# A change to a kernel

A Trainium2 kernel in raw Bass. Each change is traced through the code before it is run; then its result is given, and at the end why.

## The inputs

From the reference program:

~~~python
D_MODEL = 1024
BATCH = 1
SEQ = 512
DEPTH = 2
HEAD_DIM = 64
N_GROUP_HEADS = 4
GROUP_WIDTH = N_GROUP_HEADS * HEAD_DIM
MIX_WIDTH = 4 * GROUP_WIDTH
MLA_Q_RANK = 256
MLA_KV_RANK = 128
MLA_NOPE = 64
MLA_ROPE = 32
MLA_V = 64
SWA_KV_HEADS = 2
SWA_WINDOW = 128
IDX_HEADS = 8
IDX_DIM = 32
DSA_TOPK = 256
FOX_HEADS = 4
D_FF = 4 * D_MODEL
ROPE_THETA = 10000.0
Q_BLOCK = 128
EPS = 1e-6
IN_SPLITS = (
    MLA_Q_RANK, MLA_KV_RANK, MLA_ROPE,
    GROUP_WIDTH, SWA_KV_HEADS * HEAD_DIM, SWA_KV_HEADS * HEAD_DIM,
    GROUP_WIDTH, GROUP_WIDTH, GROUP_WIDTH, IDX_HEADS * IDX_DIM, IDX_DIM, IDX_HEADS,
    GROUP_WIDTH, GROUP_WIDTH, GROUP_WIDTH, FOX_HEADS,
)
IN_WIDTH = sum(IN_SPLITS)
DEPTH_2 = 1
HEADS_PER_GROUP = 8
ATTN_GROUPS = ((128, 1), (512, 4), (2048, 16))
N_GROUPS = len(ATTN_GROUPS)
N_ATTN_HEADS = N_GROUPS * HEADS_PER_GROUP
ATTN_WIDTH = HEADS_PER_GROUP * HEAD_DIM
QKV_WIDTH = N_GROUPS * 3 * ATTN_WIDTH
BLOCK = 128
POOL_WINDOWS = (2, 4, 8, 16)
def setup_inputs(seed=0):
    out = dict(first_inputs(seed))
    for name, value in second_inputs(seed + 1).items():
        if name != "x":
            out[name + "_2"] = value
    return out
def setup_inputs(seed=0):
    import zlib
    import numpy as np
    out = dict(_drawn_inputs(seed))
    spreads = {}
    factors = {'mla_q_norm': 8.0,
     'mla_kv_norm': 6.039,
     'swa_sinks': 8.0,
     'fox_b_f': 2.867,
     'norm_g_2': 3.683,
     'b_ada_2': 8.0,
     'pool_scale_2': 3.308}
    for name, (base, spread) in spreads.items():
        noise = np.random.default_rng([zlib.crc32(name.encode()), seed]).standard_normal(out[name].shape)
        drawn = base * np.exp(spread * noise) if base else spread * noise
        out[name] = __import__('jax').numpy.asarray(drawn.astype(out[name].dtype))
    for name, factor in factors.items():
        out[name] = (out[name] * factor).astype(out[name].dtype)
    return out
~~~

## The kernel

This version passes the check below. Parts that the changes do not touch are left out, as marked.

~~~python
from contextlib import ExitStack
import itertools
import math
import numpy as np
import concourse.bass as bass
from concourse import mybir
F32 = mybir.dt.float32
F32R = mybir.dt.float32r
BF16 = mybir.dt.bfloat16
ALU = mybir.AluOpType
ACT = mybir.ActivationFunctionType
AX = mybir.AxisListType
P = 128
D_MODEL = 1024
SEQ = 512
DEPTH = 2
TT = SEQ // P
KT = D_MODEL // P
# ... lines 19 to 21 left out
HEADS = 4
HD = 64
# ... lines 24 to 27 left out
NEG = -1e30
# ... lines 29 to 39 left out
HALF_K = KT // 2
RAW_SLOTS = 4
SPLIT_SLOTS = 2
JOB_IDX, JOB_A, JOB_B, JOB_C, JOB_D, JOB_V = range(6)
# ... lines 44 to 46 left out
FFN_JOB = OUT_JOB + 2
FFN_GROUPS = 4
GROUP_JOBS = 4
LAYER_JOBS = FFN_JOB + FFN_GROUPS * GROUP_JOBS
LAYER_UNITS = TT * LAYER_JOBS
# ... lines 52 to 55 left out
LAYER_TR = TR_NORM2 + KT
# ... lines 57 to 68 left out
    at, pt = qk_units(0), {}
# ... lines 70 to 79 left out
QK_NO, PT_NO, LAYER_TURNS = number_turns()
# ... lines 81 to 86 left out
SIDE = ([("L",)] + [("U", t) for t in range(TT)] + [("K",)]
# ... lines 88 to 94 left out
    at = {}
# ... lines 96 to 112 left out
def spread(first, end, count):
    return {pos: (pos - first + 1) * count // (end - first) - (pos - first) * count // (end - first)
            for pos in range(first, end)}
HOSTED = {JOB_IDX: {}, JOB_A: {18: 3, 21: 1, 25: 1, 29: 1},
# ... lines 117 to 120 left out
LAYER_SC = NB + NI
LAYER_OV = NI
EARLY_ROUNDS = 2 * ROUNDS
EARLY_STEPS = side_steps(1, NS + 1)
# ... lines 125 to 132 left out
def mask_tables():
    i, j = np.arange(P)[:, None], np.arange(P)[None, :]
    before = np.where(j > i, 0.0, NEG)
# ... lines 136 to 138 left out
B2_GROUPS = (1, 2, 0)
# ... lines 140 to 145 left out
PACK = B2_H * HD + 2 * B2_H
POOL_WINDOWS = (2, 4, 8, 16)
PAD = 16
D_ATTN = B2_H * HD
COL_QKV = 0
COL_Z = 3 * 3 * D_ATTN
COL_U = COL_Z + D_ATTN
COL_ZP = COL_U + 512
# ... lines 154 to 160 stand in the diff
ADA_TILES = KT // FFN_GROUPS
ADA_PARTS = 3 * ADA_TILES
UNIT0 = DEPTH * LAYER_UNITS
# ... lines 164 to 166 left out
SC0 = DEPTH * LAYER_SC
OV0 = DEPTH * LAYER_OV
TOTAL_PIECES = PIECE0 + 2 * (OUT2 + 2)
assert TOTAL_PIECES % RAW_SLOTS == 0
def unit2(job):
    return UNIT0 + TT * job + TT * max(0, job - BRANCH if job < OUT2 else 2)
def piece2(job):
    return PIECE0 + 2 * job
def items2(g):
    if g:
        return [(g, m, 0, 4, 1) for m in range(TT)]
    return [(g, m, 2 * a, 2, 2 if m else 1) for m in range(TT) for a in range(2)]
ITEMS2 = {g: items2(g) for g in B2_GROUPS}
# ... lines 180 to 187 stand in the diff
        step = dil if g < 2 else STRIDE
        for u in range(SKEW):
            n = (2 * P - 1 - u) * step
            if n < 0 or n % dil or n // dil > win // dil:
                hot[NUM_BUCKETS, g, u] = 1.0
                continue
# ... lines 194 to 216 left out
UNITS_CREDIT, PAIR_CREDIT, IDX_CREDIT = TT, 2, 4
# ... lines 218 to 220 left out
        self.eng, self.sem, self.n = eng, sem, 0
    def done(self, ins):
        self.n += 1
        ins.then_inc(self.sem, 1)
        self.eng.wait_ge(self.sem, self.n)
# ... lines 226 to 228 left out
class Room:
    def __init__(self, nc, at):
        self.nc, self.at = nc, at
    def place(self, name, shape, dt=F32):
        t = self.nc.alloc_sbuf_tensor_at(name, shape, dt, offset=self.at)
        self.at += -(-(2 if dt == BF16 else 4) * math.prod(shape[1:]) // 32) * 32
        return t
def build(nc, A, out):
    ctx = ExitStack()
    with ctx:
        def sem(name):
            return ctx.enter_context(nc.semaphore(name))
# ... lines 241 to 249 left out
        X = base.place("X", [P, TT, D_MODEL])
# ... lines 251 to 253 left out
        masks = base.place("masks", [P, 5 * P])
        window, causal, upto = masks[:, 0:2 * P], masks[:, P:2 * P], masks[:, 2 * P:3 * P]
        ones, ident = masks[:, 3 * P:4 * P], masks[:, 4 * P:5 * P]
# ... lines 257 to 271 left out
        room = Room(nc, hT_at)
        h_hi, h_lo = room.place("h_hi", [P, KT, SEQ], F32R), room.place("h_lo", [P, KT, SEQ], F32R)
        free_at = room.at
        room = Room(nc, hT_at)
# ... lines 276 to 279 left out
        room = Room(nc, free_at)
# ... lines 281 to 315 left out
        room = Room(nc, xn_at)
# ... lines 317 to 321 left out
        w_ada = Room(nc, free_at).place("w_ada", [P, ADA_TILES, 3 * D_MODEL])
        room = Room(nc, free_at)
        xn2 = room.place("xn2", [P, TT, D_MODEL])
        room = Room(nc, room.at + 8 * D_MODEL)
# ... lines 326 to 344 stand in the diff
        mod_b, mod = room.place("mod_b", [P, 2 * KT]), room.place("mod", [P, 2 * KT])
        norm_col, pool_gain = room.place("norm_col", [P, KT]), room.place("pool_gain", [P, 4])
        halves = room.place("halves", [P, 2, 2, TT])
        var2, root2, rstd2, newton2 = (room.place(n, [P, 2, TT]) for n in ("var2", "root2", "rstd2", "newton2"))
        inv_count = room.place("inv_count", [P, len(POOL_WINDOWS), PAD])
        head_max, head_neg, head_sum = (
            room.place(n, [P, 3, TT, B2_H]) for n in ("head_max", "head_neg", "head_sum"))
        best, part_a, part_b = (room.place(n, [P, TT, B2_H]) for n in ("best", "part_a", "part_b"))
        G = ctx.enter_context(nc.psum_tensor("G", [P, 4, 512], F32))
        S = ctx.enter_context(nc.psum_tensor("S", [P, 4, 512], F32))
# ... lines 355 to 362 left out
        bank_filled, bank_drained = sem("bank_filled"), sem("bank_drained")
        tr_filled, tr_drained = sem("tr_filled"), sem("tr_drained")
# ... lines 365 to 369 left out
        small_filled, small_drained = sem("small_filled"), sem("small_drained")
        idx_filled, idx_drained = sem("idx_filled"), sem("idx_drained")
        score_filled, score_drained = sem("score_filled"), sem("score_drained")
        o_filled, o_drained = sem("o_filled"), sem("o_drained")
# ... lines 374 to 389 left out
        mod_filled, mod_taken, scaled_ready = sem("mod_filled"), sem("mod_taken"), sem("scaled_ready")
        half_squared, xn2_ready = sem("half_squared"), sem("xn2_ready")
        x_added = sem("x_added")
        x_scaled, hot_loaded, pool_w_loaded = sem("x_scaled"), sem("hot_loaded"), sem("pool_w_loaded")
# ... lines 394 to 405 stand in the diff
                c0 = {Z_JOB: COL_Z, U_JOB: COL_U, ZP_JOB: COL_ZP, GATE_JOBS: COL_GA, GATE_JOBS + 1: COL_GA + 512,
                      GATE_JOBS + 2: COL_GP, GATE_JOBS + 3: COL_GP + 512}[job]
                w, k0 = A["w_in_2"], half * HALF_K
            elif job < OUT2:
                w, c0, k0 = A["w_pool_br_2"] if half else A["w_attn_br_2"], 512 * (job - BRANCH), 0
# ... lines 411 to 416 left out
        def second_params(sp):
            sp.wait_ge(tr_drained, TR0 + PAIR_CREDIT)
# ... lines 419 to 426 left out
            ):
                sp.dma_start(dst, src, allow_slow_non_contiguous=True).then_inc(b2_loaded, 16)
        def second_loads(sp):
            for job in range(OUT2 + 2):
# ... lines 431 to 434 left out
                if job == QKV:
                    sp.wait_ge(xn2_ready, TT)
                    sp.wait_ge(skew_saved, 16)
# ... lines 438 to 458 stand in the diff
            return v.rearrange("p (n w) -> p n w", w=P if g else 2 * P)
        def second_scalar(act, split_high, square_sums, square_roots):
            def ahead(job, half):
                c = 2 * (job + 1) + half
                s = c % RAW_SLOTS
                act.wait_ge(raw_loaded[s], DEPTH * LAYER_LOADS[s] + 16 * (c // RAW_SLOTS + 1))
                if half:
                    act.wait_ge(bank_filled, unit2(job + 1))
                elif BRANCH <= job < OUT2:
                    act.wait_ge(bank_filled, unit2(job) + TT)
# ... lines 469 to 478 stand in the diff
                    act.wait_ge(scaled_ready, TT * half + t + 1)
                    for n, rows in enumerate((xn2, X)):
                        k = 2 * (TT * half + t) + n
                        if k >= 2:
                            act.wait_ge(half_squared, k - 1)
                        act.activation(h_full[:, n, :], rows[:, t, at], ACT.Square,
                                       accum_out=halves[:, half, n, t:t + 1]).then_inc(half_squared, 1)
# ... lines 486 to 488 left out
            for k in range(KT):
                act.wait_ge(tr_filled, TR2_NORM + k + 1)
                if k >= 2:
# ... lines 492 to 537 stand in the diff
                ahead(job, 1)
            for j in range(2):
                at = slice(512 * j, 512 * j + 512)
                for t in range(TT):
                    act.wait_ge(x_added, TT * j + t + 1)
                    act.activation(xn2[:, t, at], X[:, t, at], ACT.Square, accum_out=halves[:, j, 0, t:t + 1]
# ... lines 544 to 547 left out
        def second_vector(dve, step, root, normal_rows):
            def mean_square(t):
# ... lines 550 to 552 left out
                dve.tensor_scalar(var[:, one], sumsq[:, one], 1.0 / D_MODEL, EPS, ALU.mult, ALU.add).then_inc(var_ready, 1)
# ... lines 554 to 579 left out
            for k in range(KT):
                dve.wait_ge(full_ready, k + 1)
                step.done(dve.tensor_copy(h_hi[:, k, :], h_full[:, k % 2, :]))
                dve.tensor_tensor(h_lo[:, k, :], h_full[:, k % 2, :], h_hi[:, k, :].bitcast(F32),
                                  ALU.subtract).then_inc(tr_drained, 1)
            def row_maxima(g, i):
                it = item_base(g) + i
                _, m, tile0, tiles, blocks = ITEMS2[g][i]
                dve.wait_ge(score_filled, SC0 + it + 1)
# ... lines 589 to 595 left out
                ins.then_inc(score_drained, 1)
                dve.wait_ge(score_drained, SC0 + it + 1 + PAIR_CREDIT)
                for e in range(2):
                    heads = slice(2 * tile0 + e, 2 * (tile0 + tiles) + e - 1, 2)
                    ins = dve.tensor_reduce(head_max[:, g, m, heads], own(g, by_tile(g, prob2[:, it % 2, e, :]), blocks),
                                            AX.X, ALU.max)
                step.done(ins)
# ... lines 603 to 624 stand in the diff
            def combine(no, m_a, d_a, m_b, d_b, last):
                step.done(dve.tensor_tensor(best[:], m_a, m_b, ALU.max))
                dve.tensor_tensor(part_a[:], m_a, best[:], ALU.subtract)
                dve.tensor_tensor(part_b[:], m_b, best[:], ALU.subtract).then_inc(combine_max, 1)
                dve.wait_ge(combine_exp, no)
# ... lines 630 to 637 left out
                else:
                    dve.tensor_copy(sum_a[:, :, om], best[:])
                for rows, part in ((sum_a, part_a), (sum_b, part_b)):
                    for t in range(TT):
                        ins = dve.tensor_tensor(heads_of(rows[:, t, ov]), heads_of(rows[:, t, ov]),
# ... lines 643 to 710 stand in the diff
            dve.engine_nop().then_inc(split_ready, 1)
# ... lines 712 to 722 stand in the diff
                    step.done(dve.tensor_tensor(a, a, b, ALU.add))
                    two_parts(h_hi[:, 4 * e + t, :], h_lo[:, 4 * e + t, :], a).then_inc(split_ready, 1)
            for j in range(2):
                for t in range(TT):
                    dve.wait_ge(bank_filled, unit2(OUT2 + j) + t + 1)
                    n, at = t % 2, slice(512 * j, 512 * j + 512)
                    tmp = win[:, n, PAD:]
                    dve.tensor_tensor(tmp, G[:, t, :], gate_row[:, at], ALU.mult).then_inc(bank_drained, 1)
                    dve.wait_ge(bank_drained, unit2(OUT2 + j) + t + 1 + UNITS_CREDIT)
                    dve.tensor_tensor(X[:, t, at], X[:, t, at], tmp, ALU.add).then_inc(x_added, 1)
# ... lines 733 to 740 left out
        def second_tensor(pe, three, product, in_rows, in_columns, turn_rows, turn_unit):
            def all_drained(job):
                pe.wait_ge(bank_drained, unit2(job) + UNITS_CREDIT)
# ... lines 744 to 751 left out
            ins.then_inc(mod_filled, 1)
            pe.wait_ge(tr_drained, TR2_NORM + PAIR_CREDIT)
            pe.wait_ge(mod_ready, 1)
            for t in range(TT):
                pe.wait_ge(xn2_ready, t + 1)
                for k in range(HALF_K):
                    if t == 0 and k == 1:
                        pe.wait_ge(mod_taken, 1)
                    ins = pe.transpose(S[:, k, P * t:P * t + P], xn2[:, t, P * k:P * k + P], ident)
                    if t == TT - 1:
                        ins.then_inc(tr_filled, 1)
            turn_rows(TR2_NORM, lambda k, t: xn2[:, t, P * k:P * k + P], HALF_K, KT)
# ... lines 764 to 840 stand in the diff
                for half, (hi, lo) in enumerate(((at_hi, at_lo), (pt_hi, pt_lo))):
                    pe.wait_ge(low_ready, piece2(BRANCH + e) + half + 1 + RAW_SLOTS)
                    for t in range(TT):
                        unit = unit2(BRANCH + e) + TT * half + t
                        pe.wait_ge(bank_drained, unit + 1)
# ... lines 846 to 848 left out
                        ins.then_inc(bank_filled, 1)
            for j in range(2):
                product(unit2(OUT2 + j), piece2(OUT2 + j), in_rows(h_hi, h_lo), inputs_ready=lambda half:
                        pe.wait_ge(split_ready, 1 + TT * (1 + (half or j))))
# ... lines 853 to 886 left out
        def _(sp):
            def cols(w, l, half, c0, c1, k0=0):
                rows = slice((k0 + half * HALF_K) * P, (k0 + (half + 1) * HALF_K) * P)
# ... lines 890 to 896 left out
            for l in range(DEPTH):
# ... lines 898 to 945 left out
                def group_loads(g):
                    for c in range(2 * GROUP_JOBS):
# ... lines 948 to 957 left out
                        if c == 4 and l == DEPTH - 1:
                            sp.wait_ge(ada_free, g + 1)
                            rows = slice(ADA_TILES * g * P, ADA_TILES * (g + 1) * P)
# ... lines 961 to 972 left out
        def _(pool):
# ... lines 974 to 976 left out
            def split_low(number, c):
                pool.wait_ge(high_ready, number + 1)
                for k in range(0, HALF_K, 2):
                    part = slice(k, k + 2)
# ... lines 981 to 1038 left out
                def ahead(job, half):
                    c = 2 * (job + 1) + half
                    s = c % RAW_SLOTS
                    upto = loads_upto(c) if job + 1 < FFN_JOB else LOADS_TO_GROUPS[s] + 16
                    split_high(c, l * LAYER_LOADS[s] + upto, jobs + (job + 1))
# ... lines 1044 to 1171 left out
                def take_probs(i):
                    width = P * len(key_tiles(i))
                    act.wait_ge(turn_filled, turns + (PT_NO[i, 1] + 1))
                    if i >= 2:
                        act.wait_ge(o_filled, item0 + (i - 1))
                    act.activation(probT[:, i % 2, 1, 0:width], G[:, 1, 0:width], ACT.Copy).then_inc(odd_drained, 1)
# ... lines 1178 to 1468 left out
                def row_maxima(i):
                    width, half = P * len(key_tiles(i)), i % 2
                    dve.wait_ge(score_filled, score0 + (i + 1))
                    dve.tensor_reduce(neg_max[:, half, :], S[:, 2 * half:2 * half + 2, 0:width], AX.X, ALU.max,
                                      negate=True).then_inc(neg_max_ready, 1)
# ... lines 1474 to 1476 left out
                def take_probs(i):
                    width = P * len(key_tiles(i))
                    dve.wait_ge(turn_filled, turns + (PT_NO[i, 0] + 1))
                    if i >= 2:
                        dve.wait_ge(o_filled, item0 + (i - 1))
                    dve.tensor_copy(probT[:, i % 2, 0, 0:width], G[:, 0, 0:width]).then_inc(even_drained, 1)
# ... lines 1483 to 1488 left out
                def take_output(i):
                    p, qt = ITEMS[i]
                    g, hp = PAIRS[p]
                    q = slice(P * qt, P * qt + P)
                    dve.wait_ge(o_filled, item0 + (i + 1))
                    dve.tensor_copy(mixed(g, hp)[:, q], G[:, 2 + i % 2, 0:P]).then_inc(o_drained, 1)
# ... lines 1495 to 1579 left out
            def product(unit, number, operands, n=512, inputs_ready=None, between=None, hosted=None):
                for half in range(2):
                    if inputs_ready:
                        inputs_ready(half)
                    pe.wait_ge(low_ready, number + (half + 1 + RAW_SLOTS))
                    for t in range(TT):
                        if half == 0:
                            pe.wait_ge(bank_drained, unit + (t + 1))
                        for kk in range(HALF_K):
                            ins = three(G[:, t, 0:n], *operands(t, half * HALF_K + kk, half, kk),
                                        half == 0 and kk == 0, half == 1 and kk == HALF_K - 1)
                            if kk == HALF_K - 1:
                                if half:
                                    ins.then_inc(bank_filled, 1)
                                elif t == TT - 1:
                                    ins.then_inc(half_used, 1)
                            if hosted:
                                hosted(16 * half + HALF_K * t + kk)
                    if half == 0 and between:
                        between()
            def in_rows(hi, lo, n=512):
                return lambda t, k, s, kk: (hi[:, k, P * t:P * t + P], lo[:, k, P * t:P * t + P],
                                            w_hi[:, s, kk, 0:n], w_lo[:, s, kk, 0:n])
            def in_columns(hi, lo):
                return lambda t, k, s, kk: (w_hi[:, s, kk, P * t:P * t + P], w_lo[:, s, kk, P * t:P * t + P],
                                            hi[:, k, :], lo[:, k, :])
            def turn_unit(tr, bank, parts):
                pe.wait_ge(tr_drained, tr + 1)
                turn(bank, parts)
# ... lines 1609 to 1803 left out
                def give_probs(i):
                    pe.wait_ge(prob_scaled, item0 + (i + 1))
                    for e in range(2):
                        no = PT_NO[i, e]
                        turn_free(no)
                        for b in range(len(key_tiles(i))):
                            ins = pe.transpose(G[:, no % 2, P * b:P * b + P], prob[:, i % 2, e, P * b:P * b + P], ident)
                        ins.then_inc(turn_filled, 1)
                def values(p, e, kb):
                    g, hp = PAIRS[p]
                    if g == "A":
                        return mla_v[:, kb, HD * (2 * hp + e):HD * (2 * hp + e) + HD]
                    at = HD * (2 * hp + e) + (256 if g == "D" else 0)
                    return rows_v[:, kb, at:at + HD]
                def give_output(i):
                    p = ITEMS[i][0]
                    tiles = key_tiles(i)
                    turns_taken(PT_NO[i, 1])
                    pe.wait_ge(o_drained, item0 + (i + 1))
                    for e, dst in enumerate(output_bank(i)):
                        for b, kb in enumerate(tiles):
                            ins = pe.matmul(dst, values(p, e, kb), probT[:, i % 2, e, P * b:P * b + P],
                                            start=b == 0, stop=b == len(tiles) - 1)
                    ins.then_inc(o_filled, 1)
# ... lines 1828 to 1874 left out
    arrays, ins, outs = {}, {}, []
# ... lines 1876 to 1878 left out
        ins[name] = nc.dram_tensor(f"in_{name}_dram", a.shape, _mybir.dt.from_np(a.dtype), kind="ExternalInput").ap()
    for i, (shape, dtype) in enumerate(_OUTS):
# ... lines 1881 to 1886 left out
~~~

## The check

Each version is built for the chip and then run in the instruction-level simulator with its race detector on. The run must end, and the outputs must be finite and agree with the reference within bounds. A version can fail by a data race, a semaphore race, a deadlock, NaN or inf, wrong values, a read of memory that it has not written, or a refusal by the build. The simulator fills memory that was never written with NaN and refuses most reads of bytes that still belong to an earlier tile.

## Change 1, to the kernel above

~~~diff
--- before.py
+++ after.py
@@ -154,7 +154,7 @@
 COL_GA = COL_ZP + 512
 COL_GP = COL_GA + D_MODEL
 QKV = 0
-Z_JOB, U_JOB, ZP_JOB = 9, 10, 11
+U_JOB, ZP_JOB, Z_JOB = 9, 10, 11
 GATE_JOBS = 12
 BRANCH = 16
 OUT2 = 18
@@ -180,8 +180,15 @@
 def item_base(g):
     return sum(len(ITEMS2[x]) for x in B2_GROUPS[:B2_GROUPS.index(g)])
 TR2_NORM = TR0
-TR2_ATT = TR2_NORM + KT
-TR2_Z = TR2_ATT + 2 * sum(len(x) for x in ITEMS2.values())
+TR2_Z = TR2_NORM + KT
+NI2 = sum(len(x) for x in ITEMS2.values())
+HOSTED2 = {job: {} for job in range(GATE_JOBS)}
+def host_steps(jobs, items, first, end):
+    for pos, count in spread(first, end, 2 * items + 1).items():
+        HOSTED2[jobs[pos // 32]][pos % 32] = count
+host_steps((QKV + 3, QKV + 4), len(ITEMS2[B2_GROUPS[0]]), 2, 62)
+host_steps((QKV + 6, QKV + 7), len(ITEMS2[B2_GROUPS[1]]), 2, 62)
+host_steps((U_JOB, ZP_JOB, Z_JOB), len(ITEMS2[B2_GROUPS[2]]), 2, 94)
 def bucket_tables():
     hot = np.zeros((NUM_BUCKETS + 1, 3, SKEW), np.float32)
     for g, (win, dil) in enumerate(B2_WINDOW):
@@ -326,19 +333,27 @@
         h_full = room.place("h_full", [P, 2, SEQ])
         last_at = room.at
         room = Room(nc, free_at)
-        qkv = room.place("qkv", [P, 16, SEQ])
-        stage_at = room.at
+        qkv = room.place("qkv", [P, 20, SEQ])
+        far_at = room.at
         bias_far = room.place("bias_far", [P, 2, B2_H, P])
+        near_at = room.at
         bias_near = room.place("bias_near", [P, B2_H, 2 * P])
-        prob2, probT2 = room.place("prob2", [P, 2, 2, SEQ]), room.place("probT2", [P, 2, 2, SEQ])
-        sum_a, sum_b = room.place("sum_a", [P, TT, PACK]), room.place("sum_b", [P, TT, PACK])
+        prob2_at = room.at
+        prob2 = room.place("prob2", [P, 2, 2, SEQ])
+        sum_a = room.place("sum_a", [P, TT, PACK])
+        sum_b_at = room.at
+        sum_b = room.place("sum_b", [P, TT, PACK])
         last_at = max(last_at, room.at)
-        room = Room(nc, stage_at)
-        at_hi, at_lo = room.place("at_hi", [P, 4, SEQ], F32R), room.place("at_lo", [P, 4, SEQ], F32R)
-        pt_hi, pt_lo = room.place("pt_hi", [P, 4, SEQ], F32R), room.place("pt_lo", [P, 4, SEQ], F32R)
-        win = room.place("win", [P, 3, PAD + SEQ])
-        pool_w = room.place("pool_w", [P, 4, P])
-        assert room.at <= last_at
+        def again(at, name, dt=F32, shape=(P, 4, SEQ)):
+            return Room(nc, at).place(name, list(shape), dt)
+        block_at = lambda n: free_at + n * 4 * 4 * SEQ
+        pt_hi, pt_lo = again(block_at(0), "pt_hi", F32R), again(block_at(4), "pt_lo", F32R)
+        at_hi, at_lo = again(near_at, "at_hi", F32R), again(prob2_at, "at_lo", F32R)
+        far, sig_zp = again(far_at, "far"), again(prob2_at, "sig_zp")
+        win = again(sum_b_at, "win", F32, (P, 3, PAD + SEQ))
+        pool_w = masks[:, 0:4 * P].rearrange("p (g e) -> p g e", g=4)
+        u_rows, zp_rows, sig_z = qkv[:, 0:4], qkv[:, 16:20], qkv[:, 4:8]
+        gates = [qkv[:, 8:12], qkv[:, 12:16], far, qkv[:, 4:8]]
         assert ada_end <= last_at
         room = Room(nc, last_at)
         gate_row, gain_row = room.place("gate_row", [P, D_MODEL]), room.place("gain_row", [P, D_MODEL])
@@ -394,12 +409,14 @@
         mod_ready, full_ready, neg2_ready, prob2_ready = (
             sem(n) for n in ("mod_ready", "full_ready", "neg2_ready", "prob2_ready"))
         combine_max, combine_exp = sem("combine_max"), sem("combine_exp")
+        even2_filled, odd2_filled, even2_taken, odd2_taken = (
+            sem(n) for n in ("even2_filled", "odd2_filled", "even2_taken", "odd2_taken"))
         pack_ready, pack_saved, pack_loaded = sem("pack_ready"), sem("pack_saved"), sem("pack_loaded")
         z_rows_ready, sigma_ready, pooled_ready = sem("z_rows_ready"), sem("sigma_ready"), sem("pooled_ready")
         split_ready, out_ready, out_saved = sem("split_ready"), sem("out_ready"), sem("out_saved")
         block = ctx.enter_context(nc.Block())
         def weights2(job, half):
-            if job < Z_JOB:
+            if job < U_JOB:
                 g, s = B2_GROUPS[(job - QKV) // 3], (job - QKV) % 3
                 w, c0, k0 = A["w_in_2"], COL_QKV + (3 * g + s) * D_ATTN, half * HALF_K
             elif job < BRANCH:
@@ -438,21 +455,28 @@
                     for g in (1, 2):
                         sp.dma_start(bias_far[:, g - 1], skewed(g * B2_H, B2_H, P, P)).then_inc(bias_loaded, 16)
                     sp.dma_start(bias_near[:], skewed(0, B2_H, 0, 2 * P)).then_inc(bias_loaded, 16)
+                    sp.wait_ge(mod_filled, 1)
+                    sp.dma_start(pool_w, A["pool_w_2"][0].rearrange("g c e -> c g e")).then_inc(pool_w_loaded, 16)
                     sp.wait_ge(x_scaled, 1)
                     sp.dma_start(gain_row[:], A["final_g_2"].unsqueeze(0).broadcast_to([P, D_MODEL])
                                  ).then_inc(gain2_loaded, 16)
-                if job == QKV + 7:
+                if job == ZP_JOB:
                     sp.wait_ge(pack_ready, 1)
                     sp.dma_start(merge_dram.rearrange("(p m) c -> p m c", m=STRIDE), sum_a[:]).then_inc(pack_saved, 16)
                     sp.wait_ge(pack_saved, 16)
                     sp.dma_start(sum_b[:], merge_dram.rearrange("(t p) c -> p t c", p=P)).then_inc(pack_loaded, 16)
-                if job == ZP_JOB:
-                    sp.wait_ge(z_rows_ready, 1)
-                    sp.dma_start(pool_w[:], A["pool_w_2"][0].rearrange("g c e -> c g e")).then_inc(pool_w_loaded, 16)
             for t in range(TT):
                 sp.wait_ge(out_ready, t + 1)
                 sp.dma_start(out[0, P * t:P * t + P, :], X[:, t, :]).then_inc(out_saved, 16)
             sp.wait_ge(out_saved, 16 * TT)
+        def block_of(job):
+            return {QKV + 9: 0, QKV + 10: 4}.get(job, job % 5)
+        def places(g):
+            first = QKV + 3 * B2_GROUPS.index(g)
+            return [qkv[:, 4 * (n % 5):4 * (n % 5) + 4] for n in range(first, first + 3)]
+        def host_order(g):
+            n = len(ITEMS2[g])
+            return [(i - 1 if i else None, i if i < n else None) for i in range(n + 1)]
         def own(g, v, blocks):
             return v[:, :, P:2 * P] if not g and blocks == 1 else v
         def by_tile(g, v):
@@ -469,10 +493,6 @@
                 else:
                     act.wait_ge(half_used, DEPTH * LAYER_JOBS + job + 1 - (2 if job >= OUT2 else 0))
                 act.activation(w_hi[:, c % SPLIT_SLOTS], raw[:, c % RAW_SLOTS], ACT.Copy).then_inc(high_ready, 1)
-            def columns_out(job, place, func=ACT.Copy):
-                for t in range(TT):
-                    act.wait_ge(bank_filled, unit2(job) + t + 1)
-                    act.activation(qkv[:, place + t, :], G[:, t, :], func).then_inc(bank_drained, 1)
             for half in range(2):
                 at = slice(512 * half, 512 * half + 512)
                 for t in range(TT):
@@ -492,46 +512,69 @@
                     act.wait_ge(tr_drained, TR2_NORM + k - 1 + PAIR_CREDIT)
                 act.activation(h_full[:, k % 2, :], S[:, k % 4, :], ACT.Identity, scale=mod[:, KT + k:KT + k + 1],
                                bias=mod[:, k:k + 1]).then_inc(full_ready, 1)
-            for gn, g in enumerate(B2_GROUPS):
-                for s in range(3):
-                    job = QKV + 3 * gn + s
-                    ahead(job, 0)
-                    columns_out(job, 4 * s)
-                    ahead(job, 1)
-                for i, (_, m, tile0, tiles, blocks) in enumerate(ITEMS2[g]):
-                    it = item_base(g) + i
-                    act.wait_ge(neg2_ready, it + 1)
-                    for e in range(2):
-                        part = own(g, by_tile(g, prob2[:, it % 2, e, :]), blocks)
-                        for n in range(tiles):
-                            h = 2 * (tile0 + n) + e
-                            ins = act.activation(part[:, n, :], part[:, n, :], ACT.Exp,
-                                                 bias=head_neg[:, g, m, h:h + 1],
-                                                 accum_out=head_sum[:, g, m, h:h + 1])
-                    ins.then_inc(prob2_ready, 1)
-                if g != B2_GROUPS[0]:
-                    n = gn
-                    act.wait_ge(combine_max, n)
-                    act.activation(part_a[:], part_a[:], ACT.Exp)
-                    act.activation(part_b[:], part_b[:], ACT.Exp).then_inc(combine_exp, 1)
-            def sigmoids(job, place):
-                for t in range(TT):
-                    act.wait_ge(bank_filled, unit2(job) + t + 1)
-                    act.activation(qkv[:, place + t, :], G[:, t, :], ACT.Sigmoid).then_inc(sigma_ready, 1)
-            ahead(Z_JOB, 0)
-            sigmoids(Z_JOB, 0)
-            ahead(Z_JOB, 1)
-            ahead(U_JOB, 0)
-            columns_out(U_JOB, 4)
-            ahead(U_JOB, 1)
-            ahead(ZP_JOB, 0)
-            sigmoids(ZP_JOB, 8)
-            ahead(ZP_JOB, 1)
+            def exponentials2(g, i):
+                it = item_base(g) + i
+                _, m, tile0, tiles, blocks = ITEMS2[g][i]
+                act.wait_ge(neg2_ready, it + 1)
+                for e in range(2):
+                    part = own(g, by_tile(g, prob2[:, it % 2, e, :]), blocks)
+                    for n in range(tiles):
+                        h = 2 * (tile0 + n) + e
+                        ins = act.activation(part[:, n, :], part[:, n, :], ACT.Exp,
+                                             bias=head_neg[:, g, m, h:h + 1],
+                                             accum_out=head_sum[:, g, m, h:h + 1])
+                ins.then_inc(prob2_ready, 1)
+            def take_odd(g, i):
+                it = item_base(g) + i
+                blocks = ITEMS2[g][i][4]
+                act.wait_ge(odd2_filled, it + 1)
+                act.activation(own(g, by_tile(g, prob2[:, it % 2, 1, :]), blocks),
+                               own(g, by_tile(g, S[:, 2 * (it % 2) + 1, :]), blocks), ACT.Copy).then_inc(odd2_taken, 1)
+            def merge_exponentials(no):
+                act.wait_ge(combine_max, no)
+                act.activation(part_a[:], part_a[:], ACT.Exp)
+                act.activation(part_b[:], part_b[:], ACT.Exp).then_inc(combine_exp, 1)
+            def side2():
+                for g in B2_GROUPS:
+                    for before, now in host_order(g):
+                        if before is not None:
+                            take_odd(g, before)
+                        if now is not None:
+                            exponentials2(g, now)
+                        yield
+                        if before is not None:
+                            yield
+            steps2 = side2()
+            put_out = {QKV + 7: len(ITEMS2[B2_GROUPS[0]]), U_JOB: NI2 - len(ITEMS2[0])}
+            def host2(job):
+                dst = far if job == Z_JOB else qkv[:, 4 * block_of(job):4 * block_of(job) + 4]
+                for pos in range(32):
+                    if pos == 15:
+                        ahead(job, 0)
+                    if pos >= 16 and pos % 4 == 3:
+                        t = pos // 4 - TT
+                        if t == 0 and job in put_out:
+                            act.wait_ge(o_drained, OV0 + put_out[job] + PAIR_CREDIT)
+                        act.wait_ge(bank_filled, unit2(job) + t + 1)
+                        act.activation(dst[:, t, :], G[:, t, :], ACT.Copy).then_inc(bank_drained, 1)
+                    for _ in range(HOSTED2[job].get(pos, 0)):
+                        next(steps2)
+                ahead(job, 1)
+            for job in range(GATE_JOBS):
+                host2(job)
+                if job == QKV + 7:
+                    merge_exponentials(1)
+            merge_exponentials(2)
+            act.wait_ge(o_drained, OV0 + NI2 + PAIR_CREDIT)
+            act.activation(sig_zp[:], zp_rows, ACT.Sigmoid).then_inc(sigma_ready, 1)
+            act.activation(sig_z, far[:], ACT.Sigmoid).then_inc(sigma_ready, 1)
             for n in range(4):
                 ahead(GATE_JOBS + n, 0)
-                if n == 1:
-                    act.wait_ge(split_ready, 1)
-                columns_out(GATE_JOBS + n, 4 * n, ACT.Sigmoid)
+                if n == 2:
+                    act.wait_ge(z_rows_ready, 1)
+                for t in range(TT):
+                    act.wait_ge(bank_filled, unit2(GATE_JOBS + n) + t + 1)
+                    act.activation(gates[n][:, t, :], G[:, t, :], ACT.Sigmoid).then_inc(bank_drained, 1)
                 ahead(GATE_JOBS + n, 1)
             for job in range(BRANCH, OUT2 + 1):
                 ahead(job, 0)
@@ -603,22 +646,19 @@
                 heads = slice(2 * tile0, 2 * (tile0 + tiles))
                 dve.tensor_scalar(head_neg[:, g, m, heads], head_max[:, g, m, heads], -1.0, None,
                                   ALU.mult).then_inc(neg2_ready, 1)
-            def take_probs(g, i):
+            def take_even(g, i):
                 it = item_base(g) + i
                 blocks = ITEMS2[g][i][4]
-                if it >= 2:
-                    dve.wait_ge(o_filled, OV0 + it - 1)
-                for e in range(2):
-                    dve.wait_ge(tr_filled, TR2_ATT + 2 * it + e + 1)
-                    dve.tensor_copy(own(g, by_tile(g, probT2[:, it % 2, e, :]), blocks),
-                                    own(g, by_tile(g, G[:, e, :]), blocks)).then_inc(tr_drained, 1)
+                dve.wait_ge(even2_filled, it + 1)
+                dve.tensor_copy(own(g, by_tile(g, prob2[:, it % 2, 0, :]), blocks),
+                                own(g, by_tile(g, S[:, 2 * (it % 2), :]), blocks)).then_inc(even2_taken, 1)
             def take_output(g, i):
                 it = item_base(g) + i
                 _, m, tile0, tiles, _ = ITEMS2[g][i]
                 dve.wait_ge(o_filled, OV0 + it + 1)
                 n = 2 * HD * tiles
                 rows = sum_b if g == 2 else sum_a
-                dve.tensor_copy(rows[:, m, 2 * HD * tile0:2 * HD * tile0 + n], G[:, 2 + it % 2, 0:n]).then_inc(o_drained, 1)
+                dve.tensor_copy(rows[:, m, 2 * HD * tile0:2 * HD * tile0 + n], S[:, 2 * (it % 2), 0:n]).then_inc(o_drained, 1)
             ov, om, od = slice(0, D_ATTN), slice(D_ATTN, D_ATTN + B2_H), slice(D_ATTN + B2_H, PACK)
             def heads_of(v):
                 return v.rearrange("p (h d) -> p h d", h=B2_H)
@@ -643,68 +683,62 @@
                                                 part[:, t, :].unsqueeze(2).broadcast_to([P, B2_H, HD]), ALU.mult)
                 step.done(ins)
                 for t in range(TT):
-                    dst = qkv[:, 12 + t, :] if last else sum_a[:, t, ov]
-                    ins = dve.tensor_tensor(dst, sum_a[:, t, ov], sum_b[:, t, ov], ALU.add)
+                    ins = dve.tensor_tensor(sum_a[:, t, ov], sum_a[:, t, ov], sum_b[:, t, ov], ALU.add)
                 return ins
             for t in range(TT):
                 ins = dve.scalar_tensor_tensor(X[:, t, :], X[:, t, :], rstd2[:, 1, t:t + 1], gain_row[:], ALU.mult, ALU.mult)
             ins.then_inc(x_scaled, 1)
             dve.wait_ge(bias_loaded, 3 * 16)
             for gn, g in enumerate(B2_GROUPS):
-                row_maxima(g, 0)
-                n = len(ITEMS2[g])
-                for i in range(n):
-                    if i + 1 < n:
-                        row_maxima(g, i + 1)
-                    take_probs(g, i)
-                    if i:
-                        if g == 0 and i == 1:
+                for before, now in host_order(g):
+                    if before is not None:
+                        take_even(g, before)
+                    if now is not None:
+                        row_maxima(g, now)
+                    if before is not None:
+                        if g == 0 and before == 0:
                             dve.wait_ge(pack_saved, 16)
-                        take_output(g, i - 1)
-                take_output(g, n - 1)
-                dve.wait_ge(o_drained, OV0 + item_base(g) + n + PAIR_CREDIT)
+                        take_output(g, before)
+                dve.wait_ge(o_drained, OV0 + item_base(g) + len(ITEMS2[g]) + PAIR_CREDIT)
                 if gn == 1:
                     combine(1, head_max[:, 1], head_sum[:, 1], head_max[:, 2], head_sum[:, 2], False
                             ).then_inc(pack_ready, 1)
             dve.wait_ge(pack_loaded, 16)
             step.done(combine(2, head_max[:, 0], head_sum[:, 0], sum_b[:, :, om], sum_b[:, :, od], True))
-            def gated(job, place, first):
-                for t in range(TT):
-                    dve.wait_ge(sigma_ready, first + t + 1)
-                    e = qkv[:, place + t, :]
-                    dve.tensor_tensor(e, e, G[:, t, :], ALU.mult).then_inc(bank_drained, 1)
-                dve.wait_ge(bank_drained, unit2(job + 1) + UNITS_CREDIT)
             def two_parts(hi, lo, src):
                 step.done(dve.tensor_copy(hi, src))
                 return dve.tensor_tensor(lo, src, hi.bitcast(F32), ALU.subtract)
-            gated(Z_JOB, 0, 0)
+            dve.wait_ge(sigma_ready, 2)
             for t in range(TT):
-                ins = dve.tensor_tensor(qkv[:, 12 + t, :], qkv[:, 12 + t, :], qkv[:, t, :], ALU.mult)
+                ins = dve.tensor_tensor(sig_z[:, t, :], sig_z[:, t, :], far[:, t, :], ALU.mult)
+            step.done(ins)
+            for t in range(TT):
+                ins = dve.tensor_tensor(sum_a[:, t, ov], sum_a[:, t, ov], sig_z[:, t, :], ALU.mult)
             ins.then_inc(z_rows_ready, 1)
-            for k in range(4):
-                dve.wait_ge(tr_filled, TR2_Z + k + 1)
-                two_parts(at_hi[:, k, :], at_lo[:, k, :], S[:, 2 + k % 2, :]).then_inc(tr_drained, 1)
+            for t in range(TT):
+                ins = dve.tensor_tensor(zp_rows[:, t, :], zp_rows[:, t, :], sig_zp[:, t, :], ALU.mult)
+            step.done(ins)
             step.done(dve.memset(win[:, :, 0:PAD], 0.0))
-            dve.wait_ge(bank_drained, unit2(U_JOB + 1) + UNITS_CREDIT)
-            dve.wait_ge(tr_drained, TR2_Z + 4 + PAIR_CREDIT)
             for g, w in enumerate(POOL_WINDOWS):
-                u, pooled = qkv[:, 4 + g, :], qkv[:, 12 + g, :]
+                u = u_rows[:, g, :]
                 step.done(dve.tensor_copy(win[:, 0, PAD:], u))
                 at = 0
                 for n in range(g + 1):
                     step.done(dve.tensor_tensor(win[:, 1 + n % 2, PAD:], win[:, at, PAD:],
                                                 win[:, at, PAD - 2 ** n:PAD + SEQ - 2 ** n], ALU.add))
                     at = 1 + n % 2
-                step.done(dve.scalar_tensor_tensor(pooled, win[:, at, PAD:], 1.0 / w, u, ALU.mult, ALU.subtract))
+                step.done(dve.scalar_tensor_tensor(u, win[:, at, PAD:], 1.0 / w, win[:, 0, PAD:], ALU.mult, ALU.subtract))
                 step.done(dve.tensor_tensor(win[:, at, PAD:2 * PAD], win[:, at, PAD:2 * PAD], inv_count[:, g, :], ALU.mult))
-                ins = dve.tensor_tensor(pooled[:, 0:PAD], win[:, at, PAD:2 * PAD], u[:, 0:PAD], ALU.subtract)
+                ins = dve.tensor_tensor(u[:, 0:PAD], win[:, at, PAD:2 * PAD], win[:, 0, PAD:2 * PAD], ALU.subtract)
                 ins.then_inc(pooled_ready, 1)
                 dve.wait_ge(pooled_ready, g + 1)
-            gated(ZP_JOB, 8, TT)
+            for k in range(4):
+                dve.wait_ge(tr_filled, TR2_Z + k + 1)
+                two_parts(at_hi[:, k, :], at_lo[:, k, :], S[:, k, :]).then_inc(tr_drained, 1)
             for g in range(4):
                 dve.wait_ge(small_filled, SM2_POOL + g + 1)
                 full = win[:, g % 2, PAD:]
-                dve.scalar_tensor_tensor(full, S[:, g % 2, :], pool_gain[:, g:g + 1], qkv[:, 8 + g, :], ALU.mult,
+                dve.scalar_tensor_tensor(full, S[:, g % 2, :], pool_gain[:, g:g + 1], zp_rows[:, g, :], ALU.mult,
                                          ALU.mult).then_inc(small_drained, 1)
                 dve.wait_ge(small_drained, SM2_POOL + g + 1 + PAIR_CREDIT)
                 step.done(two_parts(pt_hi[:, g, :], pt_lo[:, g, :], full))
@@ -712,11 +746,11 @@
             dve.wait_ge(bank_drained, unit2(BRANCH) + UNITS_CREDIT)
             for e in range(2):
                 for t in range(TT):
-                    a = qkv[:, 4 * e + t, :]
+                    a = gates[e][:, t, :]
                     dve.wait_ge(bank_filled, unit2(BRANCH + e) + t + 1)
                     dve.tensor_tensor(a, a, G[:, t, :], ALU.mult).then_inc(bank_drained, 1)
                 for t in range(TT):
-                    a, b = qkv[:, 4 * e + t, :], qkv[:, 8 + 4 * e + t, :]
+                    a, b = gates[e][:, t, :], gates[2 + e][:, t, :]
                     dve.wait_ge(bank_filled, unit2(BRANCH + e) + TT + t + 1)
                     dve.tensor_tensor(b, b, G[:, t, :], ALU.mult).then_inc(bank_drained, 1)
                     dve.wait_ge(bank_drained, unit2(BRANCH + e) + TT + t + 1 + UNITS_CREDIT)
@@ -764,77 +798,89 @@
             def give_scores(g, i):
                 it = item_base(g) + i
                 _, m, tile0, tiles, blocks = ITEMS2[g][i]
-                pe.wait_ge(score_drained, SC0 + it + 1)
+                if it >= 2:
+                    pe.wait_ge(o_drained, OV0 + it - 1 + PAIR_CREDIT)
                 q = slice(m, None, STRIDE) if g else slice(P * m, P * m + P)
                 k = q if g else slice(P * (m + 1 - blocks), P * m + P)
+                queries, keys, _ = places(g)
                 for n in range(tiles):
                     for e in range(2):
                         at = slice(HD * e, HD * e + HD)
                         dst = own(g, by_tile(g, S[:, 2 * (it % 2) + e, :]), blocks)[:, n, :]
-                        ins = pe.matmul(dst, qkv[at, tile0 + n, q], qkv[at, 4 + tile0 + n, k], start=True, stop=True)
+                        ins = pe.matmul(dst, queries[at, tile0 + n, q], keys[at, tile0 + n, k], start=True, stop=True)
                 ins.then_inc(score_filled, 1)
             def give_probs(g, i):
                 it = item_base(g) + i
                 blocks = ITEMS2[g][i][4]
                 pe.wait_ge(prob2_ready, it + 1)
-                for e in range(2):
-                    pe.wait_ge(tr_drained, TR2_ATT + 2 * it + e + 1)
+                for e, filled in enumerate((even2_filled, odd2_filled)):
                     for b in range(4):
                         if not g and blocks == 1 and b % 2 == 0:
                             continue
-                        ins = pe.transpose(G[:, e, P * b:P * b + P], prob2[:, it % 2, e, P * b:P * b + P], ident)
-                    ins.then_inc(tr_filled, 1)
+                        ins = pe.transpose(S[:, 2 * (it % 2) + e, P * b:P * b + P], prob2[:, it % 2, e, P * b:P * b + P], ident)
+                    ins.then_inc(filled, 1)
             def give_output(g, i):
                 it = item_base(g) + i
                 _, m, tile0, tiles, blocks = ITEMS2[g][i]
-                pe.wait_ge(tr_drained, TR2_ATT + 2 * it + 2 + PAIR_CREDIT)
-                pe.wait_ge(o_drained, OV0 + it + 1)
+                pe.wait_ge(even2_taken, it + 1)
+                pe.wait_ge(odd2_taken, it + 1)
+                values = places(g)[2]
                 for n in range(tiles):
                     for e in range(2):
                         h = 2 * (tile0 + n) + e
-                        dst = G[:, 2 + it % 2, HD * (2 * n + e):HD * (2 * n + e) + HD]
+                        dst = S[:, 2 * (it % 2), HD * (2 * n + e):HD * (2 * n + e) + HD]
                         for b in range(blocks):
                             place = n if g else 2 * n + 2 - blocks + b
-                            ins = pe.matmul(dst, probT2[:, it % 2, e, P * place:P * place + P],
-                                            qkv[:, 8 + m + 1 - blocks + b, HD * h:HD * h + HD],
+                            ins = pe.matmul(dst, prob2[:, it % 2, e, P * place:P * place + P],
+                                            values[:, m + 1 - blocks + b, HD * h:HD * h + HD],
                                             start=b == 0, stop=b == blocks - 1)
                 ins.then_inc(o_filled, 1)
+            def side2():
+                for gn, g in enumerate(B2_GROUPS):
+                    all_drained(QKV + 3 * gn + 3)
+                    for before, now in host_order(g):
+                        if before is not None:
+                            give_probs(g, before)
+                        if now is not None:
+                            give_scores(g, now)
+                        yield
+                        if before is not None:
+                            give_output(g, before)
+                            yield
+            steps2 = side2()
+            def host2(job):
+                def step2(pos):
+                    for _ in range(HOSTED2[job].get(pos, 0)):
+                        next(steps2)
+                return step2
             for gn, g in enumerate(B2_GROUPS):
-                all_drained(QKV + 3 * gn)
                 for s in range(3):
                     job = QKV + 3 * gn + s
                     rows = every_fourth(h_hi, h_lo) if g else in_rows(h_hi, h_lo)
                     ready = (lambda half: pe.wait_ge(tr_drained, TR2_NORM + HALF_K * (half + 1) + PAIR_CREDIT)) if job == QKV else None
-                    product(unit2(job), piece2(job), rows if s == 2 else in_columns(h_hi, h_lo), inputs_ready=ready)
-                all_drained(QKV + 3 * gn + 3)
-                n = len(ITEMS2[g])
-                give_scores(g, 0)
-                for i in range(n):
-                    if i + 1 < n:
-                        give_scores(g, i + 1)
-                    give_probs(g, i)
-                    if i:
-                        give_output(g, i - 1)
-                give_output(g, n - 1)
-                pe.wait_ge(o_drained, OV0 + item_base(g) + n + PAIR_CREDIT)
-            pe.wait_ge(score_drained, SC0 + len(ITEMS2[1]) + len(ITEMS2[2]) + len(ITEMS2[0]) + PAIR_CREDIT)
-            product(unit2(Z_JOB), piece2(Z_JOB), in_rows(h_hi, h_lo))
-            all_drained(U_JOB)
-            product(unit2(U_JOB), piece2(U_JOB), in_columns(h_hi, h_lo))
-            pe.wait_ge(z_rows_ready, 1)
-            for k in range(4):
-                turn_unit(TR2_Z + k, S[:, 2 + k % 2, :], lambda t: qkv[:, 12 + t, P * k:P * k + P])
-            all_drained(ZP_JOB)
-            product(unit2(ZP_JOB), piece2(ZP_JOB), in_columns(h_hi, h_lo))
-            for n in range(4):
-                product(unit2(GATE_JOBS + n), piece2(GATE_JOBS + n), in_columns(h_hi, h_lo))
-                if n:
-                    continue
-                pe.wait_ge(pool_w_loaded, 16)
-                for g in range(4):
+                    product(unit2(job), piece2(job), rows if s == 2 else in_columns(h_hi, h_lo), inputs_ready=ready,
+                            hosted=host2(job))
+            for job in (U_JOB, ZP_JOB, Z_JOB):
+                product(unit2(job), piece2(job), in_rows(h_hi, h_lo) if job == Z_JOB else in_columns(h_hi, h_lo),
+                        hosted=host2(job))
+            def mixing(pos):
+                if pos % 3 == 1 and pos // 3 < 4:
+                    k = pos // 3
+                    if k == 0:
+                        pe.wait_ge(o_drained, OV0 + NI2 + PAIR_CREDIT)
+                        pe.wait_ge(z_rows_ready, 1)
+                    turn_unit(TR2_Z + k, S[:, k, :], lambda t: sum_a[:, t, P * k:P * k + P])
+                if pos >= 17 and pos % 3 == 2 and pos < 29:
+                    g = pos // 3 - 5
+                    if g == 0:
+                        pe.wait_ge(pool_w_loaded, 16)
+                        pe.wait_ge(tr_drained, TR2_Z + 2 + PAIR_CREDIT)
                     pe.wait_ge(pooled_ready, g + 1)
                     pe.wait_ge(small_drained, SM2_POOL + g + 1)
-                    pe.matmul(S[:, g % 2, :], pool_w[:, g, :], qkv[:, 12 + g, :], start=True, stop=True).then_inc(small_filled, 1)
+                    pe.matmul(S[:, g % 2, :], pool_w[:, g, :], u_rows[:, g, :], start=True, stop=True).then_inc(small_filled, 1)
+            for n in range(4):
+                product(unit2(GATE_JOBS + n), piece2(GATE_JOBS + n), in_columns(h_hi, h_lo),
+                        hosted=mixing if n == 2 else None)
             all_drained(BRANCH)
             pe.wait_ge(split_ready, 1)
             for e in range(2):
~~~

### Trace

1. Hunks in order.
- Jobs: U=9, ZP=10, Z=11. `TR2_Z` moves down to `TR2_NORM + KT`. `HOSTED2` places 2n+1 attention steps inside later products.
- Space: `qkv` grows to 20 rows, `probT2` goes, and `far`, `sig_zp`, `pt_*`, `at_*`, `win`, `pool_w` become aliases.
- Semaphores: `even2_*` and `odd2_*` are new.
- SP: `pool_w` loads into `masks`, and the pack DMAs move to ZP_JOB.
- ACT: `host2`, `take_odd`, then two sigmoids from SBUF, then gates into `gates[n]`.
- DVE: `take_even`, output from S, pooling in place.
- PE: side steps, with turns and pool matmuls in `mixing`.

2. Space. Before: 32768+8192+8192+8192+8192+8448+8448 = 82432 bytes. After: 40960+8192+8192+8192+8448+8448 = 82432. `win` takes 3·528·4 = 6336 of `sum_b`'s 8448. The total is unchanged.

3. Step counts. Items are 4, 4, 8, so steps are 9, 9, 17. The PE generator yields once for `(None, 0)` and twice for each of n later pairs, which makes 2n+1. ACT's does the same. Neither generator is exhausted by `next`.

4. Could blocks be overwritten while in use? Jobs 0..8 take blocks 0,1,2 / 3,4,0 / 1,2,3, and `places` gives the same. Job 5 rewrites block 0 (group 1 queries) after the steps in jobs 3 and 4; ACT's wait on `bank_filled` of job 5 follows those PE reads. Job 9 takes block 0 (group 2 values, last read in job 7) and job 10 takes block 4. `xn2` (blocks 0, 1) and `h_full` (from byte 24576, block 3) are finished with before job 0 fills its banks, since job 0's second half waits for all eight `tr_drained`. Closed.

5. S banks for item `it`: 2·(it%2) and the next. Item 0 uses 0 and 1. Item 2 waits `o_drained, OV0 + 1 + PAIR_CREDIT`, the drain of item 0. The odd bank's ACT read is covered because PE's `give_output` waited `odd2_taken`. Transposes overwrite scores only after `prob2_ready`. Output overwrites the even bank after both takes. Each output accumulation group finishes before the next `start` in the bank, which respects the written-bit rule on the Trainium skill's PSUM page. Item 15 repeats this with banks 2 and 3.

6. `prob2` reuse: `take_even` overwrites its half after `even2_filled`, that is after its transposes. `row_maxima(i)` rewrites the slot of i-2 after DVE's `take_output` of i-2 waited `o_filled`. ACT's `take_odd` rewrites what ACT exponentiated, with the chain `prob2_ready`, PE, `odd2_filled` between. Closed by those waits.

7. Could hosting deadlock? PE fills banks at positions 19, 23, 27, 31 before its step there, and ACT empties at the same positions before its step. `ahead(job, 0)` at 15 follows `half_used` at 15. Within a step, PE gives probs of i-1 and scores of i; ACT takes odd i-1, then exponentiates i; DVE takes even i-1, maxima i, output i-1. No cycle. SP's pack at job 10 needs `pack_ready`, which needs `merge_exponentials(1)` after job 7, while job 10's loads need job 8's pieces split, which `ahead(7, ...)` does. DVE's `pack_saved` wait in job 9 is met.

8. `pool_w` over `masks[:, 0:4P]`: the transposes use `ident` at 4P:5P, outside it. `mod_filled` follows the PE work before it and `xn2_ready` follows the layers' DVE work. Other late readers of `masks` fall in left-out lines.

9. `far` over `bias_far`: ACT first writes it in job 11. At U_JOB ACT waited `o_drained` for 8 items, after DVE's last far-bias read. That direction closes.

10. ACT's own reads of what ACT wrote. Two new instructions read SBUF rows evacuated by ACT: `act.activation(sig_zp[:], zp_rows, ACT.Sigmoid)` and `act.activation(sig_z, far[:], ACT.Sigmoid)`. For `zp_rows` (job 10), PE's job 11 at t=3 waits `bank_drained` at unit+4, which with four credits means all job 10 copies completed, and ACT then waits job 11's `bank_filled`. Ordered.

11. `far` is written at job 11 positions 19, 23, 27, 31. The last hosted step is absolute position 93, which is position 29. After `far[:, 3, :]` is written at 31, ACT's waits are:
- `ahead(11, 1)`: `raw_loaded` for piece 25, and `bank_filled` at `unit2(12)`, which says job 11 was filled, before the copy.
- `combine_max` 2: DVE work fed by the last outputs and `pack_loaded`; DVE does not wait on `bank_drained` there.
- `o_drained` at NI2: incremented before the combine.

None depends on job 11's last `bank_drained`. PE does wait for it at job 12, but ACT waits on job 12's `bank_filled` only after the sigmoids. DVE waits `combine_exp` 2, yet nothing brings that back to ACT before the read.

12. Does ACT's queue order suffice? The Trainium skill's VectorE page says the DRAIN does not make a same-engine read after write safe, names a ScalarE accumulator output read stale by the next op, and says AWS's compiler treats such a pair as needing a semaphore. The kernel agrees: ACT's scratch reuse waits `half_squared` at k-1, and DVE uses `step.done`. Several activations stand between write and read, so values would probably be right, but no wait orders the pair. This is a data race on `far`, at least on row 3.

13. Remaining places. DVE reads `far` after `sigma_ready` 2. `z_rows_ready` protects `far` and `sig_z` from gates 2 and 3. `pt_hi[g]` replaces `u_rows[g]` after `small_filled`; `pt_lo[g]` replaces `zp_rows[g]` after the `small_drained` wait. `mixing` turns at 1, 4, 7, 10 and pools at 17, 20, 23, 26; pools wait the first two turn drains. DVE pools before reading the turns, so PE is not in a cycle. Pooling subtracts the `win[:, 0]` copy after its own waits. No fault there.

14. Weighing: schedule, space, PSUM and counts close. The one unclosed pair is ACT's copy into `far` and ACT's sigmoid reading it, present on every schedule. The forecast is a data race report; the doubt is whether the detector accepts ACT order with other activations between.

Verdict before the run: it fails with a data race (chance of passing: 27 in 100).

### Result

The version failed with a data race.

~~~text
RaceCondition: Single-core race (core 0)
READ(far_142) without proper synchronization with prior op WRITE(far_142) which is Activation instruction #831, but this READ is only synchronized with Activation instructions through #830.
Prior Instruction I-2545 : ACT Activation wait:S[bank_filled]>=239 out=[dt.float32@far_142_set+1024:[[2048, 128], [1, 512]]] in=[dt.float32@G_set+1024:[[2048, 128], [1, 512]], 0, 1, 0] func=ActivationFunctionType.Copy  update:S[bank_drained]++1
Current Instruction I-2556 : ACT Activation out=[dt.float32@qkv_132_set+2048:[[10240, 128], [1, 2048]]] in=[dt.float32@far_142_set:[[2048, 128], [1, 2048]], 0, 1, 0] func=ActivationFunctionType.Sigmoid  update:S[sigma_ready]++1
~~~

## Trying a fix

Steps 11 and 12 found this. The WRITE, #831 with `bank_filled` >= 239, is job 11's copy into row t=2 of `far`. The READ is the `sig_z` sigmoid. Row 3 is equally open. Waiting for job 11's last `bank_drained` closes both.

~~~diff
--- before.py
+++ after.py
@@ -568,4 +568,5 @@
             act.wait_ge(o_drained, OV0 + NI2 + PAIR_CREDIT)
             act.activation(sig_zp[:], zp_rows, ACT.Sigmoid).then_inc(sigma_ready, 1)
+            act.wait_ge(bank_drained, unit2(GATE_JOBS) + UNITS_CREDIT)
             act.activation(sig_z, far[:], ACT.Sigmoid).then_inc(sigma_ready, 1)
             for n in range(4):
~~~

The threshold is the four credits plus every unit before `GATE_JOBS`, so it is met exactly when row 3 of `far` is written. All counted increments precede the wait in ACT's queue, so it cannot deadlock, and later increments come after it. No space changes. The remaining risk is a fault past this point that the first one hid, in the pooling, the aliases or `mixing`; their printed waits recount as closed. Chance of passing: 83 in 100.

The patched version passed the check.

The run confirms that the added wait orders both open rows and that no second fault was hidden; the patched version was not run on a chip. The patch cures the fault and keeps the whole change. It gives up only ACT's freedom to start the `far` sigmoid before its own copies complete. "All counted increments precede the wait in ACT's queue" is shown for jobs 0 to 11 only: `UNIT0` covers units whose drains stand in left-out lines.

## Why change 1 failed

The rule that decides the case, which the message applies: an Activation read of bytes that Activation wrote needs a wait that reaches that write or an explicit drain between them, and queue order does not count. Before the change the sigmoids read `G` directly, after a `bank_filled` wait on PE's write.

Chip harm is unclear: the Trainium skill's VectorE page reports stale reads between adjacent same-engine operations and says that one intervening DVE operation removes them. Here several activations intervene, on ScalarE, and the simulator's report alone does not show that a chip would read stale values.

The trace in hindsight. The forecast was right. Step 11 decided it by listing ACT's waits and finding none on job 11's last `bank_drained`; step 12 supplied the rule. Step 12's "at least on row 3" holds but is short: row 2 is unordered too, because the hosted step at position 29 does nothing on ACT, and the last `take_odd`, likely the last Activation that the `o_drained` wait covers, sits at 24. The result settles step 14's doubt: the detector does not accept ACT order with activations between. Step 10's ordering of `zp_rows` stands by the code. Step 8 left late readers of `masks` to unprinted lines; the patched version passed in the simulator with that alias.

To carry over. When an engine reads bytes that it wrote itself, as where an evacuation is split into a copy to SBUF and a later activation, trace each wait before the read back to the last write it covers, row by row. Unless the chain also waits for a later instruction of this engine, a wait reached through hosted work covers only the rows copied before that work's last instruction on this engine.
